# A change to a kernel

A Trainium2 kernel in Tile. Each change is traced through the code before it is run; then its result is given, and at the end why.

## The inputs

From the reference program:

~~~python
D_MODEL = 2048
BATCH = 1
SEQ = 256
DEPTH = 2
PLE_DIM = 256
D_FF = 4 * D_MODEL
EPS = 1e-6
NEG = -1e30
FORCE_BONUS = 1e6
LRU_WIDTH = D_MODEL // 2
LRU_HEADS = 16
LRU_HEAD_DIM = LRU_WIDTH // LRU_HEADS
CONV_WIDTH = 4
LRU_C = 8.0
POOL_WIDTH = D_MODEL // 2
POOL_WINDOWS = (2, 4, 8, 16)
POOL_GROUPS = len(POOL_WINDOWS)
POOL_GROUP_DIM = POOL_WIDTH // POOL_GROUPS
AB_IN = 2 * LRU_WIDTH + POOL_WIDTH
AB_MIX = LRU_WIDTH + POOL_WIDTH
N_HEADS = 16
HEAD_DIM = D_MODEL // N_HEADS
N_KV = 4
HPG = N_HEADS // N_KV
KV_WIDTH = N_KV * HEAD_DIM
CMP_LEN = 32
CMP_STRIDE = 16
CMP_HIDDEN = 512
SEL_LEN = 64
SEL_TOPN = 16
WINDOW = 512
N_BRANCH = 3
Q_BLOCK = 32
C_MIX = N_HEADS * HEAD_DIM
C_IN = C_MIX + 6 * KV_WIDTH + N_BRANCH * N_HEADS
N_EVEN = (DEPTH + 1) // 2
N_ODD = DEPTH // 2
HEAD_DIM_2 = 128
N_HEADS_2 = D_MODEL // HEAD_DIM_2
A_Q_HEADS = N_HEADS_2 // 2
A_KV_HEADS = A_Q_HEADS // 4
A_HALF_WINDOW = 128
B_HEADS = N_HEADS_2 - A_Q_HEADS
C_HEADS = N_HEADS_2
GRID_W = 64
def setup_inputs(seed=0):
    out = dict(first_inputs(seed))
    for name, value in second_inputs(seed + 1).items():
        if name != "x":
            out[name + "_2"] = value
    return out
def setup_inputs(seed=0):
    import zlib
    import numpy as np
    out = dict(_drawn_inputs(seed))
    spreads = {}
    factors = {'ab_conv_b': 3.252,
     'ab_b_rgate': 8.0,
     'ab_b_igate': 6.57,
     'c_cmp_pos_k': 8.0,
     'c_cmp_pos_v': 8.0,
     'ln_ple_g': 7.008,
     'ln_ab_2': 7.061,
     'sink_a_2': 8.0,
     'ln_c_2': 8.0,
     'rpb_c_2': 6.201,
     'ln_f_2': 2.854}
    for name, (base, spread) in spreads.items():
        noise = np.random.default_rng([zlib.crc32(name.encode()), seed]).standard_normal(out[name].shape)
        drawn = base * np.exp(spread * noise) if base else spread * noise
        out[name] = __import__('jax').numpy.asarray(drawn.astype(out[name].dtype))
    for name, factor in factors.items():
        out[name] = (out[name] * factor).astype(out[name].dtype)
    return out
~~~

## The kernel

This version passes the check below. Parts that the changes do not touch are left out, as marked.

~~~python
import numpy as np
import concourse.bass as bass
import concourse.tile as tile
from concourse import mybir
F32 = mybir.dt.float32
F32R = mybir.dt.float32r
AF = mybir.ActivationFunctionType
ALU = mybir.AluOpType
AX = mybir.AxisListType
D = 2048
T = 256
KC = D // 128
NEG = -1e30
NRAW = 6
NHI = 5
NLO = 4
NMM = 3
NEVT = 5
NWARM = 11
FIRST = 384
NPOOL = 8
RAMP = 1
LATE = "late"
GELU_C = 0.044715
GELU_S = 0.7978845608028654
HD_SCALE = 128 ** -0.5
def unit_order(ns, nk, dn, dk, ks=None):
    first = ns[:dn]
    ks = list(range(nk)) if ks is None else ks
    out = [(k, n) for n in first for k in ks[:nk - dk]]
    out += [(k, n) for n in first for k in ks[nk - dk:]]
    out += [(k, n) for n in ns[dn:] for k in ks]
    return out
# ... lines 34 to 37 left out
def ab2_ns():
    out = []
    for kv in range(2):
        out += [8 + kv, 10 + kv] + [4 * kv + j for j in range(4)]
        if kv:
            out += [36 + j for j in range(4)]
    for h in range(8):
        out += [20 + h, 28 + h, 12 + h]
        out += [36 + 4 + h]
    return out + [36 + 12 + j for j in range(4)]
def c2_ns():
    out = []
    for h in range(16):
        out += [16 + h, 32 + h, h]
        if h >= 3:
            out += [48 + h - 3]
    return out + [48 + 13, 48 + 14, 48 + 15]
def first_order(ns, nk, lag1, lag2):
    a, b, c = ns[:3]
    out = []
    for k in range(nk):
        out += [(k, a)] + ([(k, b)] if k < nk - lag1 else []) + ([(k, c)] if k < nk - lag2 else [])
    out += [(k, b) for k in range(nk - lag1, nk)] + [(k, c) for k in range(nk - lag2, nk)]
    return out + [(k, n) for n in ns[3:] for k in range(nk)]
ORDERS = {
    "l0_in": first_order(L0_NS, KC, 5, 10),
    "l0_out": unit_order(list(range(16)), KC, 3, 3, list(range(8, 16)) + list(range(8))),
    "out": unit_order(list(range(16)), KC, 3, 3),
    "ffn": unit_order(list(range(16)), KC, 2, 2),
    "proj": unit_order(list(range(16)), 2, 0, 0),
    "l1_in": unit_order(L1_NS, KC, 3, 2),
    "ab2_in": unit_order(ab2_ns(), KC, 3, 2),
    "c2_in": unit_order(c2_ns(), KC, 2, 2),
}
class Gemm:
    def __init__(self, w, order, rhs, evac, packed=True, pair=False):
        self.packed, self.pair = packed, pair
        self.w, self.rhs, self.evac = w, rhs, evac
        self.units = order
        self.last = {n: i for i, (k, n) in enumerate(order)}
        self.first = {}
        for i, (k, n) in enumerate(order):
            self.first.setdefault(n, i)
        self.ps = {}
        self.fin = None
        self.ready = lambda n: True
        assert len(order) % 16 == 0
        self.slabs = [(self, i) for i in range(len(order) // 16)]
class Builder:
    def __init__(self, tc, a, out, stop=None):
        self.tc, self.nc, self.a, self.out, self.stop = tc, tc.nc, a, out, stop
        self.tasks = []
        self.evacs = []
        self.lates = []
        self.n_open = 0
        self.n_sq = self.t_live = 0
    def mm3(self, out, wh, wl, xh, xl, start=True, stop=True):
        self.mm(out, wh, xh, start, False)
        self.mm(out, wh, xl, False, False)
        self.mm(out, wl, xh, False, stop)
    def mm(self, out, lhsT, rhs, start=True, stop=True):
        self.nc.tensor.matmul(out, lhsT, rhs, start=start, stop=stop)
    def act(self, out, in_, func=AF.Copy, **kw):
        self.nc.scalar.activation(out, in_, func, **kw)
    def tt(self, out, a, b, op):
        self.nc.vector.tensor_tensor(out, a, b, op)
    def stt(self, out, a, s, b, op0, op1):
        self.nc.vector.scalar_tensor_tensor(out, a, s, b, op0, op1)
    def ts(self, out, a, s1, s2=None, op0=ALU.mult, op1=None):
        if op1 is None:
            self.nc.vector.tensor_scalar(out, a, s1, None, op0)
        else:
            self.nc.vector.tensor_scalar(out, a, s1, s2, op0, op1)
    def split(self, dst, src):
        self.act(dst[:, 0:T], src)
        self.lates.append(lambda: self.tt(dst[:, T:2 * T], src, dst[:, 0:T].bitcast(F32), ALU.subtract))
    def comb(self, ps):
        l = self.scr.tile([128, T], F32, name="ev_l", tag="ev_l", bufs=2)
        self.act(l, ps[:, 0:T])
        t = self.scr.tile([128, T], F32, name="ev_t", tag="ev_t", bufs=NEVT)
        self.tt(t, ps[:, T:2 * T], l, ALU.add)
        return t
    def spawn(self, gen):
        t = [gen, None]
        self.tasks.append(t)
        self.step(t)
    def tick(self):
        for t in list(self.tasks):
            self.step(t)
        self.do_evacs()
    def do_evacs(self):
        while self.evacs:
            g, n = self.evacs[0]
            if g.fin is None and not g.ready(n) or g.fin is not None and self.t_live >= NEVT - 2:
                break
            self.evacs.pop(0)
            ps = g.ps.pop(n)
            self.n_open -= 1
            if g.fin is None:
                g.evac(n, ps)
                continue
            t = self.comb(ps)
            if g.ready(n):
                g.fin(n, t)
            else:
                self.t_live += 1
                self.spawn(self.later(g, n, t))
    def later(self, g, n, t):
        yield (lambda: g.ready(n))
        self.t_live -= 1
        g.fin(n, t)
    def late(self):
        while self.lates:
            f = self.lates.pop(0)
            if callable(f):
                f()
            else:
                self.step(f, True)
    def step(self, t, again=False):
        if again or t[1] is None or (t[1] is not LATE and t[1]()):
            try:
                t[1] = next(t[0])
                if t[1] is LATE:
                    self.lates.append(t)
            except StopIteration:
                self.tasks.remove(t)
    def room(self):
        n = 0
        while self.n_open >= NMM:
            self.tick()
            self.late()
            n += 1
            assert n < 100
        self.n_open += 1
    def busy(self):
        return bool(self.evacs or self.tasks or self.lates)
    def drain(self):
        n = 0
        while self.busy():
            self.tick()
            self.late()
            n += 1
            assert n < 1000
    def stream_init(self, stream):
        self.slabs = stream
        self.raw = {}
        self.his, self.los = {}, {}
        self.n_dma = 0
        self.n_split = self.n_hi = 0
        self.pos = 0
    def load(self, upto):
        while self.n_dma < min(upto, 2 * len(self.slabs)):
            g, i = self.slabs[self.n_dma // 2]
            q = self.n_dma % 2
            r = self.rawp.tile([128, 1024], F32, name="raw", tag="raw", bufs=NRAW)
            cuts = (0, FIRST, 1024) if self.n_dma == 0 else (0, 1024)
            for c0, c1 in zip(cuts, cuts[1:]):
                self.nc.sync.dma_start(r[:, c0:c1], g.w[2 * i + q][:, c0:c1])
            self.raw[self.n_dma] = r
            self.n_dma += 1
    def first_piece(self):
        hi = self.his0 = self.splp.tile([128, 1024], F32R, name="whi", tag="whi", bufs=NHI)
        lo = self.los0 = self.splp.tile([128, 1024], F32R, name="wlo", tag="wlo", bufs=NLO)
        r = self.raw[0]
        self.act(hi[:, 0:FIRST], r[:, 0:FIRST])
        self.late()
        self.tt(lo[:, 0:FIRST], r[:, 0:FIRST], hi[:, 0:FIRST].bitcast(F32), ALU.subtract)
    def do_hi(self, upto):
        while self.n_hi < min(upto, 2 * len(self.slabs)):
            j = self.n_hi
            self.load(j + NRAW)
            hi = self.his0 if j == 0 else self.splp.tile([128, 1024], F32R, name="whi", tag="whi", bufs=NHI)
            c = slice(FIRST if j == 0 else 0, 1024)
            self.act(hi[:, c], self.raw[j][:, c])
            self.his[j] = hi
            self.n_hi += 1
    def do_split(self, upto):
        while self.n_split < min(upto, 2 * len(self.slabs)):
            j = self.n_split
            self.do_hi(j + 1)
            lo = self.los0 if j == 0 else self.splp.tile([128, 1024], F32R, name="wlo", tag="wlo", bufs=NLO)
            r = self.raw.pop(j)
            c = slice(FIRST if j == 0 else 0, 1024)
            self.tt(lo[:, c], r[:, c], self.his[j][:, c].bitcast(F32), ALU.subtract)
            self.los[j] = lo
            self.n_split += 1
    def run(self, nslab):
        for s in range(self.pos, self.pos + nslab):
            g, i = self.slabs[s]
            for h in range(2):
                j = 2 * s + h
                if s + 1 < len(self.slabs):
                    g2, i2 = self.slabs[s + 1]
                    if not isinstance(g2, Gemm):
                        g2.prep(i2, h)
                self.do_hi(j + min(NHI, RAMP + 1 + j // 4))
                self.do_split(j + min(NLO, RAMP + j // 4))
                self.tick()
                self.late()
                hi, lo = self.his.pop(j), self.los.pop(j)
                if isinstance(g, Gemm):
                    for u in range(8):
                        ui = i * 16 + h * 8 + u
                        k, n = g.units[ui]
                        x = g.rhs(k)
                        c = slice(u * 128, (u + 1) * 128)
                        st, la = ui == g.first[n], ui == g.last[n]
                        if st and not (g.pair and n % 2):
                            self.room()
                            g.ps[n] = self.psum.tile([128, 512], F32, name="mm", tag="mm", bufs=NMM)
                        if not g.packed:
                            ps = g.ps[n - n % 2][:, (n % 2) * T:(n % 2 + 1) * T] if g.pair else g.ps[n][:, 0:T]
                            self.mm(ps, hi[:, c], x[:, 0:T], start=st, stop=False)
                            self.mm(ps, hi[:, c], x[:, T:2 * T], start=False, stop=False)
                            self.mm(ps, lo[:, c], x[:, 0:T], start=False, stop=la)
                        elif la:
                            ps = g.ps[n]
                            self.mm(ps[:, T:2 * T], lo[:, c], x[:, 0:T], start=False, stop=False)
                            self.mm(ps, hi[:, c], x, start=st, stop=True)
                        else:
                            ps = g.ps[n]
                            self.mm(ps, hi[:, c], x, start=st, stop=False)
                            self.mm(ps[:, T:2 * T], lo[:, c], x[:, 0:T], start=False, stop=False)
                        if la and not (g.pair and n % 2 == 0):
                            self.evacs.append((g, n - 1 if g.pair else n))
                            if u < 6:
                                self.do_evacs()
                else:
                    g.emit(i, h, hi, lo)
        self.pos += nslab
    def norm_begin(self, gcol, dst, eps, delay=3):
        s = self.scr.tile([128, T], F32, name="sumsq", tag="sumsq", bufs=2)
        return dict(g=gcol, dst=dst, eps=eps, sum=s, done=0, rstd=None, delay=delay, more=[])
    def sq_tile(self):
        return self.scr.tile([128, T], F32, name="sq", tag="sq", bufs=4)
    def sq_add(self, acc, x, first, now=False):
        if first:
            self.act(acc, x, AF.Square)
        else:
            q = self.sq_tile()
            self.act(q, x, AF.Square)
            def add():
                self.n_sq -= 1
                self.tt(acc, acc, q, ALU.add)
            self.n_sq += 1
            if self.n_sq > 3 or now:
                add()
            else:
                self.lates.append(add)
    def operand(self, d, h, g):
        self.act(d[:, 0:T], h, AF.Copy, scale=g)
        self.lates.append(lambda: self.stt(d[:, T:2 * T], h, g, d[:, 0:T].bitcast(F32), ALU.mult, ALU.subtract))
    def norm_chunk(self, st, k, src=None):
        h = self.h[:, k, :] if src is None else src
        d, g = st["dst"][k], st["g"][:, k:k + 1]
        self.operand(d, h, g)
        self.sq_add(st["sum"], h, st["done"] == 0)
        st["done"] += 1
        if st["done"] == KC:
            self.spawn(self.norm_end(st))
    def stat(self, accs, out):
        for t in range(2):
            for i, acc in enumerate(accs):
                self.mm(out[:, t:t + 1], acc[:, t * 128:(t + 1) * 128], self.ones[:, 0:1], i == 0, i == len(accs) - 1)
    def rsqrt(self, v):
        y = self.scr.tile([128, 2], F32, name="rs_y", tag="rs_y", bufs=2)
        u = self.scr.tile([128, 2], F32, name="rs_u", tag="rs_u", bufs=2)
        self.nc.gpsimd.tensor_tensor(y, v, self.mhalf, ALU.pow)
        for _ in range(2):
            self.tt(u, y, y, ALU.mult)
            self.tt(u, u, v, ALU.mult)
            self.ts(u, u, -0.5, 1.5, ALU.mult, ALU.add)
            self.tt(y, y, u, ALU.mult)
        return y
    def spread(self, y):
        dg = self.scr.tile([128, T], F32, name="dg", tag="dg", bufs=1)
# ... lines 314 to 317 left out
        ps = self.psum.tile([128, 512], F32, name="sc", tag="sc", bufs=2)
        for t in range(2):
            self.mm(ps[:, t * 128:(t + 1) * 128], self.ones, dg[:, t * 128:(t + 1) * 128])
        yield LATE
        r = self.scr.tile([128, T], F32, name="rstd", tag="rstd", bufs=2)
        self.act(r, ps[:, 0:T])
        return r
    def norm_end(self, st):
        for _ in range(st["delay"]):
            yield
        ps = self.psum.tile([128, 512], F32, name="sc", tag="sc", bufs=2)
        self.stat([st["sum"]] + st["more"], ps)
        yield LATE
        v = self.scr.tile([128, 2], F32, name="rs_v", tag="rs_v", bufs=2)
        self.ts(v, ps[:, 0:2], 1.0 / D, st["eps"], ALU.mult, ALU.add)
        y = self.rsqrt(v)
        st["rstd"] = yield from self.spread(y)
    def residual(self, n, t, nxt):
        self.tt(self.h[:, n, :], self.h[:, n, :], t, ALU.add)
        if nxt is not None:
            self.norm_chunk(nxt, n)
    def tok_major(self, v, dst, exact=True):
        yield
        ps = self.psum.tile([128, 512], F32, name="sc", tag="sc", bufs=2)
        for t in range(2):
            self.nc.tensor.transpose(ps[:, t * 128:(t + 1) * 128], v[:, t * 128:(t + 1) * 128], self.ident)
        yield LATE
        if exact:
            self.split(dst, ps[:, 0:T])
        else:
            self.act(dst, ps[:, 0:T])
    def gelu_parts(self, x, n, pool, tag="ge_u"):
        u = pool.tile([128, n], F32, name="ge_u", tag=tag, bufs=2)
        self.act(u, x, AF.Square)
        self.stt(u, u, 1.0 / GELU_C, x, ALU.add, ALU.mult)
        self.act(u, u, AF.Tanh, scale=GELU_S * GELU_C)
        return u
    def l0_setup(self, p):
        self.p0 = p
        a, nc = self.a, self.nc
        self.icnt = p.tile([128, 4, 16], F32, name="icnt")
        nc.scalar.dma_start(self.icnt, a["pool_icnt"])
        self.a_all = p.tile([128, 4, T], F32, name="a_all", tag="a_all", bufs=1)
        self.v_all = p.tile([128, 4, T], F32, name="v_all", tag="v_all", bufs=1)
        self.i_all = p.tile([128, 4, T], F32, name="i_all", tag="i_all", bufs=1)
# ... lines 363 to 366 left out
        def sm(name):
            return p.tile([128, 8], F32, name=name)
        ab, e, s, s2, acc = sm("sp_ab"), sm("sp_e"), sm("sp_s"), sm("sp_s2"), sm("sp_acc")
        g = nc.gpsimd
        def ptt(o, x, y, op):
            g.tensor_tensor(o, x, y, op)
        def pts(o, x, s1, op, s2=None, op2=None):
            if op2 is None:
                g.tensor_scalar(o, x, s1, None, op)
            else:
                g.tensor_scalar(o, x, s1, s2, op, op2)
        self.act(ab, lam, AF.Abs)
        self.act(e, ab, AF.Exp, scale=-1.0)
        self.ts(s, e, 2.0, op0=ALU.add)
        nc.vector.reciprocal(s, s)
# ... lines 382 to 397 left out
    def l0_fin(self, n, t):
        rstd = self.norm["rstd"]
        p = self.p0
        if n < 8:
            xc = p.tile([128, 3 + T], F32, name="xc", tag="xc", bufs=3)
            self.nc.gpsimd.memset(xc[:, 0:3], 0.0)
            self.tt(xc[:, 3:], t, rstd, ALU.mult)
            self.lru_live += 1
            self.spawn(self.lru(n, xc))
        elif n >= 16:
            u = p.tile([128, 16 + T], F32, name="u", tag="u", bufs=3)
            self.nc.gpsimd.memset(u[:, 0:16], 0.0)
            self.tt(u[:, 16:], t, rstd, ALU.mult)
            c = n - 16
            self.us[c] = u
            if c % 2:
                self.spawn(self.pool_group(c // 2, self.us.pop(c - 1), self.us.pop(c)))
        else:
            g = p.tile([128, T], F32, name="gt", tag="gt", bufs=3)
            self.nc.gpsimd.tensor_tensor(g, t, rstd, ALU.mult)
            self.gt_live += 1
            self.spawn(self.lru_out(n - 8, g))
    def l0_room(self, n):
        return self.lru_live < 3 if n < 8 else n >= 16 or self.gt_live < 3
    def lru(self, c, xc):
        p = self.p0
        cv = p.tile([128, T], F32, name="cv", tag="cv", bufs=3)
        gw = p.tile([128, 2, 128], F32, name="gw", tag="gw", bufs=3)
        self.nc.sync.dma_start(gw, self.a["lru_gates"][c])
        s = slice(c, c + 1)
        self.act(cv, xc[:, 0:T], AF.Identity, scale=self.vec("cw0")[:, s], bias=self.vec("cb")[:, s])
        yield LATE
        for k in range(1, 4):
            self.stt(cv, xc[:, k:k + T], self.vec(f"cw{k}")[:, s], cv, ALU.mult, ALU.add)
        yield
        yield
        for _ in range(1 if c >= 4 else 0):
            yield
        yield (lambda: self.out_n >= 4 * (c // 4))
        ps = self.psum.tile([128, 512], F32, name="sc", tag="sc", bufs=2)
        self.mm(ps[:, 0:T], gw[:, 0, :], cv)
        self.mm(ps[:, T:2 * T], gw[:, 1, :], cv)
        yield LATE
        q = c % 4
        th = p.tile([128, T], F32, name="th_r", tag="th_r", bufs=2)
        ti = p.tile([128, T], F32, name="th_i", tag="th_i", bufs=2)
# ... lines 444 to 446 left out
        self.act(av, th, AF.Exp, scale=self.nsp[:, s], bias=self.nsp[:, s])
        self.act(th, th, AF.Tanh, scale=self.psp[:, s], bias=self.psp[:, s])
        a2 = p.tile([128, T], F32, name="a2", tag="a2", bufs=2)
# ... lines 450 to 465 left out
    def lru_out(self, c, g):
        yield (lambda: self.hl[c] is not None)
        th = self.gelu_parts(g, T, self.p0)
        yield
        self.stt(g, th, 1.0, g, ALU.add, ALU.mult)
        self.stt(g, g, 0.5, self.hl[c], ALU.mult, ALU.mult)
        self.split(self.y[c], g)
        self.out_n += 1
        self.gt_live -= 1
        yield LATE
    def pool_group(self, g, u0, u1):
        p = self.p0
        pw = p.tile([128, 4, 128], F32, name="pw", tag="pw", bufs=2)
        self.nc.sync.dma_start(pw, self.a["pool_w"][g])
        ds = []
        for u in (u0, u1):
            cur, lo = u, 0
            for lev in range(g + 1):
                sh = 1 << lev
                lo += sh
                nx = p.tile([128, 16 + T], F32, name="pl", tag="pl", bufs=2)
                (self.nc.gpsimd if u is u0 else self.nc.vector).tensor_tensor(nx[:, lo:], cur[:, lo:], cur[:, lo - sh:16 + T - sh], ALU.add)
                cur = nx
            d = p.tile([128, T], F32, name="pd", tag="pd", bufs=2)
# ... lines 490 to 496 left out
        ps = self.psum.tile([128, 512], F32, name="sc", tag="sc", bufs=2)
# ... lines 498 to 507 left out
    def l1_setup(self, p):
        self.p1 = p
        self.kv = {}
        self.cmpT = [p.tile([128, 4, T], F32, name=n, tag="cmpT", bufs=2) for n in ("kcT", "vcT")]
        self.kv3 = []
        self.kcmp = self.vcmp = self.gates = None
        self.done1 = self.sc1 = 0
        self.bias1 = {}
        self.bias1_load(0)
        nc = self.nc
        self.pos_kv = p.tile([128, 2, 32], F32, name="pos_kv")
        self.st2 = p.tile([128, 60], F32, name="st2")
        self.valid = p.tile([128, 2], F32, name="cvalid")
        nc.scalar.dma_start(self.pos_kv, self.a["cmp_pos"])
        nc.scalar.dma_start(self.st2, self.a["st2"])
        nc.scalar.dma_start(self.valid, self.a["cmp_valid"])
    def l1_fin(self, n, t):
        rstd = self.norm["rstd"]
        p = self.p1
        if n < 16:
            d = p.tile([128, T], F32, name="qf", tag="qf", bufs=3)
            self.stt(d, t, HD_SCALE, rstd, ALU.mult, ALU.mult)
            q = p.tile([128, 512], F32R, name="q", tag="q", bufs=3)
# ... lines 531 to 535 left out
        elif n < 40:
            w, g = divmod(n - 24, 4)
            d = p.tile([128, T], F32, name="kvt", tag="kvt", bufs=3)
            self.tt(d, t, rstd, ALU.mult)
            if w % 2:
                v = p.tile([128, 2, 128], F32, name="vtok", tag=f"vtok{w}", bufs=3)
                self.spawn(self.l1_v(g, w, d, v))
            else:
                if g == 3 and not self.kv3:
                    self.kv3 = [p.tile([128, 2, T], F32R, name="kv3", tag="cmpT", bufs=2) for _ in range(2)]
# ... lines 546 to 550 left out
        else:
            gt = p.tile([128, T], F32, name="kvt", tag="kvt", bufs=3)
            self.tt(gt, t, rstd, ALU.mult)
            self.spawn(self.l1_gates(gt))
    def l1_room(self, n):
        if n < 16:
            return self.sc1 > n - 3
        if 24 <= n < 40 and (n - 24) // 4 % 2:
            return self.done1 >= 4 * ((n - 24) % 4 - 2)
        return True
    def l1_v(self, g, w, d, v):
        yield
        yield
        yield from self.tok_major(d, v, False)
        self.kv[g, w] = v
    def l1_gates(self, gt):
        self.act(gt, gt, AF.Tanh, scale=0.5)
# ... lines 568 to 571 left out
        ps = self.psum.tile([128, 512], F32, name="sc", tag="sc", bufs=2)
# ... lines 573 to 575 left out
        gates = self.p1.tile([128, 16, 3, 2], F32, name="gates")
# ... lines 577 to 581 left out
    class Compress:
        def __init__(self, b, w, which):
            self.b, self.w, self.which = b, w, which
            self.slabs = [(self, i) for i in range(8)]
            self.ps = None
            self.st = {}
        def prep(self, i, h):
# ... lines 589 to 591 left out
            blk = p.tile([128, 2, 60], F32, name="blk", tag="kvt", bufs=3)
            st = p.tile([128, 2, 128], F32R, name="bst", tag="bst", bufs=3)
# ... lines 594 to 601 left out
        def emit(self, i, h, hi, lo):
            b = self.b
            st = self.st.pop((i, h))
            for q in range(2):
                l = i * 4 + h * 2 + q
                if l == 0:
                    b.room()
                    self.ps = b.psum.tile([128, 512], F32, name="mm", tag="mm", bufs=NMM)
# ... lines 610 to 614 left out
        def finish(self):
            b, p = self.b, self.b.p1
            yield LATE
            cs = p.tile([128, 512], F32, name="cs", tag="P1", bufs=2)
            w2 = p.tile([128, 4, 128], F32, name="w2", tag="PT1", bufs=2)
# ... lines 620 to 624 left out
            ps = b.psum.tile([128, 512], F32, name="sc", tag="sc", bufs=2)
# ... lines 626 to 628 left out
            x = p.tile([128, 240], F32, name="cx", tag="P1", bufs=2)
# ... lines 630 to 636 left out
            ps = b.psum.tile([128, 512], F32, name="sc", tag="sc", bufs=2)
            if self.which == 0:
# ... lines 639 to 641 left out
                d = p.tile([128, 60], F32, name="kcmp")
                b.act(d, ps[:, 0:60])
                b.kcmp = d
            else:
# ... lines 646 to 650 left out
                d = p.tile([15, 4, 128], F32, name="vcmp")
                b.act(d, ps[0:15, :])
                b.vcmp = d
    def bias1_load(self, h):
        b = self.p1.tile([128, 414], F32, name="biash", tag="biash", bufs=2)
        self.nc.sync.dma_start(b, self.a["nsa_bias"][h])
        self.bias1[h] = b
    def nsa_head(self, h, q, qf):
# ... lines 659 to 665 left out
        P = p.tile([128, 768], F32, name="P1", tag="P1", bufs=2)
        pc = p.tile([128, 30], F32, name="pc1", tag="pc1", bufs=2)
        mx = p.tile([128, 6], F32, name="mx1", tag="mx1", bufs=2)
        den = p.tile([128, 6], F32, name="den1", tag="den1", bufs=2)
        P = [P[:, 0:256].rearrange("p (b k) -> p b k", b=2), P[:, 256:768].rearrange("p (b k) -> p b k", b=2)]
        kh, kl = self.kv[g, 0]
        for t in range(2):
            n = 128 * (t + 1)
            sc = self.psum.tile([128, 512], F32, name="sc", tag="sc", bufs=2)
# ... lines 675 to 703 left out
        pct = p.tile([15, T], F32, name="pct", tag="pct", bufs=2)
        for br in range(2):
            ps = self.psum.tile([128, 512], F32, name="pt", tag="pt", bufs=2)
# ... lines 707 to 712 left out
        for br in range(2):
            pt = p.tile([128, 384], F32, name="PT1", tag="PT1", bufs=2)
# ... lines 715 to 719 left out
        o = self.psum.tile([128, T], F32, name="pv", tag="pv", bufs=1)
# ... lines 721 to 728 left out
    def attn_setup(self, p):
        self.p2 = p
        self.nsink = p.tile([128, 8], F32, name="nsink")
        self.ts(self.nsink, self.vec("sink"), -1.0)
        self.o2 = {}
        self.z2 = {}
    def bias_load(self, h, src):
        b = self.p2.tile([128, 512], F32, name="bias2", tag="bias2", bufs=2)
        self.nc.sync.dma_start(b, src[h])
        self.biases[h] = b
    def attn_head(self, h, q, k, v, bias_src, sink, vready):
# ... lines 740 to 747 left out
        sc = self.psum.tile([128, 512], F32, name="sc", tag="sc", bufs=2)
# ... lines 749 to 752 left out
        P = p.tile([128, 512], F32, name="P2", tag="P2", bufs=2)
        mx = p.tile([128, 2], F32, name="mx2", tag="mx2", bufs=2)
        den = p.tile([128, 2], F32, name="den2", tag="den2", bufs=2)
# ... lines 756 to 772 left out
        ps = self.psum.tile([128, 512], F32, name="pt", tag="pt", bufs=2)
# ... lines 774 to 778 left out
        pt = p.tile([128, 2, 512], F32R, name="PT2", tag="PT2", bufs=2)
# ... lines 780 to 783 left out
        o = self.psum.tile([128, T], F32, name="pv", tag="pv", bufs=1)
# ... lines 785 to 788 left out
        ot = p.tile([128, T], F32, name="o2", tag="o2", bufs=6)
# ... lines 790 to 792 left out
    def v2_make(self, key, d):
        v = self.p2.tile([128, 512], F32R, name="v2", tag="v2", bufs=3)
        yield from self.tok_major(d, v)
        self.vs2[key] = v
    def z_out(self, h, z):
        th = self.p2.tile([128, T], F32, name="zth", tag="zth", bufs=2)
        self.act(th, z, AF.Tanh, scale=0.5)
        yield LATE
        self.stt(z, th, 1.0, z, ALU.add, ALU.mult)
        yield (lambda: h in self.o2)
        self.stt(z, z, 0.5, self.o2.pop(h), ALU.mult, ALU.mult)
        self.split(self.y[h], z)
        self.z_done += 1
        yield LATE
    def put2(self, t, tag, bufs, scale=None):
        d = self.p2.tile([128, T], F32, name=tag, tag=tag, bufs=bufs)
        if scale is None:
            self.tt(d, t, self.norm["rstd"], ALU.mult)
        else:
            self.stt(d, t, scale, self.norm["rstd"], ALU.mult, ALU.mult)
        return d
    def put2s(self, t, tag, bufs, scale=None):
        d = self.put2(t, "v2t", 2, scale)
        q = self.p2.tile([128, 512], F32R, name=tag, tag=tag, bufs=bufs)
        self.split(q, d)
        return q
    def ab2_fin(self, n, t):
        if n < 8 or 12 <= n < 20:
# ... lines 821 to 825 left out
            sink = h if h < 8 else None
            self.spawn(self.attn_head(h, q, self.ks2[key], lambda: self.vs2[key], self.a["ab_bias"], sink,
                                      lambda: key in self.vs2))
        elif n < 10 or 20 <= n < 28:
            self.ks2[("a", n - 8) if n < 10 else ("b", n - 20)] = self.put2s(t, "k2", 3)
        elif n < 12 or n < 36:
            d = self.put2(t, "v2t", 2)
            self.spawn(self.v2_make(("a", n - 10) if n < 12 else ("b", n - 28), d))
        else:
            z = self.put2(t, "z2", 5)
            self.spawn(self.z_out(n - 36, z))
    def c2_fin(self, n, t):
        w, h = divmod(n, 16)
        if w == 0:
            q = self.put2s(t, "q2", 3, HD_SCALE)
            self.spawn(self.attn_head(h, q, self.ks2[h], lambda: self.vs2[h], self.a["c_bias"], None,
                                      lambda: h in self.vs2))
        elif w == 1:
            self.ks2[h] = self.put2s(t, "k2", 3)
        elif w == 2:
            d = self.put2(t, "v2t", 2)
            self.spawn(self.v2_make(h, d))
        else:
            z = self.put2(t, "z2", 5)
            self.spawn(self.z_out(h, z))
    def up_fin(self, hid):
        def f(n, t):
            self.tt(t, t, self.norm["rstd"], ALU.mult)
            self.stt(t, t, 0.0, t, ALU.max, ALU.mult)
            self.split(hid[n], t)
        return f
    def vec(self, name):
        o, n = VEC[name]
        return self.vecs[:, o:o + n]
    def phase(self, tasks_name, nslab):
        self.run(nslab)
    def build(self):
        from contextlib import ExitStack
        tc, nc, a = self.tc, self.nc, self.a
        with ExitStack() as ctx:
            const = ctx.enter_context(tc.tile_pool(name="const", bufs=1))
            self.scr = ctx.enter_context(tc.tile_pool(name="scr", bufs=2))
            self.rawp = ctx.enter_context(tc.tile_pool(name="rawp", bufs=NRAW))
            self.splp = ctx.enter_context(tc.tile_pool(name="splp", bufs=NHI))
            self.psum = ctx.enter_context(tc.tile_pool(name="psum", bufs=1, space=bass.MemoryType.PSUM))
            self.h = const.tile([128, KC, T], F32, name="h")
            bufA = [const.tile([128, 512], F32R, name=f"A{k}") for k in range(KC)]
            bufB = [const.tile([128, 512], F32R, name=f"B{k}") for k in range(KC)]
            self.ident = const.tile([128, 128], F32, name="ident")
            self.ones = const.tile([128, 128], F32, name="ones")
            self.mhalf = const.tile([128, 2], F32, name="mhalf")
            self.vecs = const.tile([128, VEC_N], F32, name="vecs")
            def gemm(name, order, rhs, fin, packed=True):
                g = Gemm(a[name], ORDERS[order], lambda k, r=rhs: r[k], None, packed)
                g.fin = fin
                return g
            seq = []
            gl0 = gemm("w_l0_in", "l0_in", bufA, self.l0_fin)
            gl0o = gemm("w_l0_out", "l0_out", bufB, None)
            bufs = [bufA, bufB]
            def ffn(i, X, Hd):
                gs = []
                for g in range(4):
                    gs.append(Gemm(a[f"w_up{i}"][g], ORDERS["ffn"], lambda k, r=X: r[k], None))
                    gs.append(Gemm(a[f"w_dn{i}"][g], ORDERS["ffn"], lambda k, r=Hd: r[k], None))
                return gs
            f0 = ffn(0, bufA, bufB)
            pj0 = Gemm(a["w_proj0"], ORDERS["proj"], lambda k: self.px[k], None, False, True)
            gt0 = gemm("w_gate0", "ffn", bufA, None, False)
            gl1 = gemm("w_l1_in", "l1_in", bufB, self.l1_fin)
            cmpk, cmpv = Builder.Compress(self, a["w_cmp"][0], 0), Builder.Compress(self, a["w_cmp"][1], 1)
            gl1o = gemm("w_l1_out", "out", bufA, None)
            f1 = ffn(1, bufB, bufA)
            pj1 = Gemm(a["w_proj1"], ORDERS["proj"], lambda k: self.px[k], None, False, True)
            gt1 = gemm("w_gate1", "ffn", bufB, None, False)
            gab = gemm("w_ab2_in", "ab2_in", bufA, self.ab2_fin)
            gabo = gemm("w_ab2_out", "out", bufB, None)
            gc = gemm("w_c2_in", "c2_in", bufA, self.c2_fin)
            gco = gemm("w_c2_out", "out", bufB, None)
            l1 = gl1.slabs[:6]
            cs = cmpk.slabs + cmpv.slabs
            for i, s in enumerate(gl1.slabs[6:]):
                l1.append(s)
                if i < len(cs):
                    l1.append(cs[i])
            stream = gl0.slabs + gl0o.slabs
            for g in f0:
                stream = stream + g.slabs
            stream = stream + pj0.slabs + gt0.slabs + l1 + gl1o.slabs
            for g in f1:
                stream = stream + g.slabs
            stream = stream + pj1.slabs + gt1.slabs + gab.slabs + gabo.slabs + gc.slabs + gco.slabs
            self.stream_init(stream)
            nc.sync.dma_start(self.vecs, a["vecs"])
# ... lines 920 to 925 left out
            warm = const.tile([128, 2], F32, name="warm")
            self.act(warm, self.ones[:, 0:2], AF.Exp)
            ps = self.psum.tile([128, 512], F32, name="sc", tag="sc", bufs=2)
            for i in range(NWARM):
                self.mm(ps[:, 0:128], self.ones, self.ones)
            def load_p(i, p):
                self.px = [p.tile([128, 512], F32R, name=f"px{k}") for k in range(2)]
                t = p.tile([128, 2, T], F32, name="pT")
                nc.sync.dma_start(t, a["pT"][i])
                for k in range(2):
                    self.split(self.px[k], t[:, k, :])
            def set_ready(g, st, more=None):
                g.ready = lambda n: st["rstd"] is not None and (more is None or more(n))
            def mlp(i, X, st, nxt_g, nxt_eps, gs, p):
                self.norm = st
                hid = bufB if X is bufA else bufA
                for g in gs[0::2]:
                    g.fin = self.up_fin(hid)
                    set_ready(g, st)
                nst = {}
                for j, g in enumerate(gs[1::2]):
                    if j < 3:
                        g.fin = lambda n, t: self.residual(n, t, None)
                    else:
                        g.fin = lambda n, t: self.residual(n, t, nst["s"])
                for j, g in enumerate(gs):
                    if j == 1:
                        load_p(i, p)
                    if j == 7:
                        nst["s"] = self.norm_begin(self.vec(nxt_g), X, nxt_eps)
                    self.run(16)
                return nst["s"]
            def ple(i, st, pj, gt, done, p, last):
                proj = p.tile([128, KC, T], F32, name="proj")
                def pe(n, ps):
                    self.act(proj[:, n:n + 2, :], ps.rearrange("p (a b) -> p a b", a=2))
                def ge(n, ps):
                    t = self.scr.tile([128, T], F32, name="ev_t", tag="ev_t", bufs=NEVT)
                    self.tt(t, ps[:, 0:T], st["rstd"], ALU.mult)
                    self.act(t, t, AF.Tanh, scale=0.5)
                    self.spawn(ge2(n, t))
                def ge2(n, t):
                    yield
                    self.stt(t, t, 1.0, proj[:, n, :], ALU.add, ALU.mult)
                    hn = self.h[:, n, :]
                    self.stt(hn, t, 0.5, hn, ALU.mult, ALU.add)
                    done(n)
                pj.evac = pe
                gt.evac = ge
                set_ready(gt, st)
                self.run(2)
                self.run(16)
                while self.evacs or self.lates or not last():
                    self.tick()
                    self.late()
            st = self.norm_begin(self.vec("g_mix0"), bufA, 1e-6)
            self.norm = st
            set_ready(gl0, st, self.l0_room)
            self.y = bufB
            pacc = self.scr.tile([128, T], F32, name="sumsq", tag="sumsq", bufs=2)
            def square(k):
                hk = self.h[:, k, :]
                if k < NPOOL:
                    self.act(pacc if k == 0 else (q := self.sq_tile()), hk, AF.Square)
                    if k:
                        nc.gpsimd.tensor_tensor(pacc, pacc, q, ALU.add)
                else:
                    self.sq_add(st["sum"], hk, k == NPOOL)
            def squares():
                yield
                yield
                for k in range(NPOOL, KC):
                    square(k)
                    if k % 2:
                        yield
                st["more"].append(pacc)
                yield from self.norm_end(st)
            with tc.tile_pool(name="l0", bufs=1) as p:
                for k in range(KC):
                    if k in (1, 3, 6, 9, 12):
                        self.do_split(k // 3 + 1)
                    self.operand(bufA[k], self.h[:, k, :], self.vec("g_mix0")[:, k:k + 1])
                    if k == 0:
                        self.first_piece()
                    self.late()
                    if 3 <= k < NPOOL + 3:
                        square(k - 3)
                self.spawn(squares())
                self.l0_setup(p)
                self.run(24)
                nst = self.norm_begin(self.vec("g_mlp0"), bufA, 1e-6)
                gl0o.fin = lambda n, t: self.residual(n, t, nst)
                self.run(3)
                assert not [t for t in self.tasks]
            self.run(13)
            with tc.tile_pool(name="ple0", bufs=1) as p:
                nst = mlp(0, bufA, nst, "g_ple0", 1e-6, f0, p)
                n1 = self.norm_begin(self.vec("g_mix1"), bufB, 1e-6, 4)
                ple(0, nst, pj0, gt0, lambda n: self.norm_chunk(n1, n), p, lambda: n1["done"] == KC)
            self.norm = n1
            set_ready(gl1, n1, self.l1_room)
            self.y = bufA
            with tc.tile_pool(name="l1", bufs=1) as p:
                self.l1_setup(p)
                self.run(len(l1))
                nst = self.norm_begin(self.vec("g_mlp1"), bufB, 1e-6)
                gl1o.fin = lambda n, t: self.residual(n, t, nst)
                self.run(2)
                self.drain_tasks()
            self.run(14)
            pp = tc.tile_pool(name="ple1", bufs=1)
            p = pp.__enter__()
            nst = mlp(1, bufB, nst, "g_ple1", 1e-6, f1, p)
            s1 = self.scr.tile([128, T], F32, name="sumsq", tag="sumsq", bufs=2)
            na = self.norm_begin(self.vec("g_ab2"), bufA, 1e-5)
            cnt = [0]
            fin = {}
            def last_ple(n):
                hn = self.h[:, n, :]
                if cnt[0] == 0:
                    self.act(s1, hn, AF.Square)
                else:
                    q = self.sq_tile()
                    self.act(q, hn, AF.Square)
                    nc.gpsimd.tensor_tensor(s1, s1, q, ALU.add)
                self.act(hn, hn, AF.Copy, scale=self.vec("g_fin")[:, n:n + 1])
                self.operand(bufA[n], hn, na["g"][:, n:n + 1])
                self.sq_add(na["sum"], hn, cnt[0] == 0)
                cnt[0] += 1
                if cnt[0] == KC:
                    self.spawn(double_norm())
            def double_norm():
                for _ in range(5):
                    yield
                ps = self.psum.tile([128, 512], F32, name="sc", tag="sc", bufs=2)
                self.stat([s1], ps)
                self.stat([na["sum"]], ps[:, 2:4])
                yield LATE
                v = self.scr.tile([128, 2], F32, name="rs_v", tag="rs_v", bufs=2)
                self.ts(v, ps[:, 0:2], 1.0 / D, 1e-6, ALU.mult, ALU.add)
                m2 = self.scr.tile([128, 2], F32, name="rs_m", tag="rs_m", bufs=1)
                self.ts(m2, ps[:, 2:4], 1.0 / D)
                y1 = self.rsqrt(v)
                v2 = self.scr.tile([128, 2], F32, name="rs_v", tag="rs_v", bufs=2)
                self.tt(m2, m2, y1, ALU.mult)
                self.tt(m2, m2, y1, ALU.mult)
                self.ts(v2, m2, 1e-5, op0=ALU.add)
                y2 = self.rsqrt(v2)
                self.tt(y2, y2, y1, ALU.mult)
                na["rstd"] = yield from self.spread(y2)
                r1 = yield from self.spread(y1)
                for k in range(KC):
                    yield
                    self.tt(self.h[:, k, :], self.h[:, k, :], r1, ALU.mult)
                fin["ok"] = True
            ple(1, nst, pj1, gt1, last_ple, p, lambda: cnt[0] == KC)
            pp.__exit__(None, None, None)
            self.norm = na
            set_ready(gab, na)
            self.y = bufB
            with tc.tile_pool(name="b2", bufs=1) as p:
                self.attn_setup(p)
                self.ks2, self.vs2 = {}, {}
                self.started2 = self.done2 = self.z_done = 0
                self.biases = {}
                self.bias_load(0, a["ab_bias"])
                self.run(52)
                nst = self.norm_begin(self.vec("g_c2"), bufA, 1e-5)
                gabo.fin = lambda n, t: self.residual(n, t, nst)
                self.run(16)
                self.norm = nst
                set_ready(gc, nst)
                self.ks2, self.vs2 = {}, {}
                self.started2 = self.done2 = self.z_done = 0
                self.bias_load(0, a["c_bias"])
                self.run(64)
                s = self.scr.tile([128, T], F32, name="sumsq", tag="sumsq", bufs=2)
                c2 = [0]
                def last(n, t):
                    self.residual(n, t, None)
                    hn = self.h[:, n, :]
                    self.sq_add(s, hn, c2[0] == 0)
                    c2[0] += 1
                    self.act(hn, hn, AF.Copy, scale=self.vec("g_f2")[:, n:n + 1])
                gco.fin = last
                self.run(16)
                self.drain()
            ps = self.psum.tile([128, 512], F32, name="sc", tag="sc", bufs=2)
            self.stat([s], ps)
            v = self.scr.tile([128, 2], F32, name="rs_v", tag="rs_v", bufs=2)
# ... lines 1116 to 1119 left out
            try:
                while True:
                    next(sp)
            except StopIteration as e:
# ... lines 1124 to 1130 left out
    def drain_tasks(self):
        n = 0
        while self.tasks:
            self.tick()
            self.late()
            n += 1
            assert n < 1000
VEC = {}
VEC_N = 0
# ... lines 1140 to 1144 left out
def _slabs(w, order):
    k, n = w.shape
    if n % 128:
        w = np.concatenate([w, np.zeros((k, 128 - n % 128), w.dtype)], axis=1)
        n = w.shape[1]
    b = w.reshape(k // 128, 128, n // 128, 128)
    kk = np.array([u[0] for u in order])
    nn = np.array([u[1] for u in order])
    t = b[kk, :, nn, :]
    s = t.reshape(len(order) // 8, 8, 128, 128).transpose(0, 2, 1, 3)
    return np.ascontiguousarray(s.reshape(len(order) // 8, 128, 1024))
def _cols(v):
    return np.ascontiguousarray(v.reshape(-1, 128).T)
# ... lines 1158 to 1162 left out
    def qmajor(b):
        return b.reshape(2, 128, T).transpose(1, 0, 2).reshape(128, 2 * T)
# ... lines 1165 to 1167 left out
    mult = (np.abs(rel) <= 64).astype(int) + (rel % 4 == 0) + (rel % 16 == 0)
# ... lines 1169 to 1188 left out
def _layout(i):
    f = np.float32
    i = {k: np.asarray(v) for k, v in i.items()}
    o = _consts()
    o["xT"] = np.ascontiguousarray(i["x"][0].T.reshape(KC, 128, T).transpose(1, 0, 2))
    o["pT"] = np.ascontiguousarray(i["p"][:, 0].transpose(0, 2, 1).reshape(2, 2, 128, T).transpose(0, 2, 1, 3))
    o["w_l0_in"] = _slabs(i["ab_w_in"][0], ORDERS["l0_in"])
# ... lines 1196 to 1240 left out
def kernel(**inputs):
# ... lines 1242 to 1245 left out
    aps = {n: nc.dram_tensor(n, v.shape, mybir.dt.from_np(v.dtype), kind="ExternalInput").ap() for n, v in arrays.items()}
    out = nc.dram_tensor("out_0_dram", (128, KC, T), F32, kind="ExternalOutput").ap()
# ... lines 1248 to 1254 left out
~~~

## The check

Each version is built for the chip and then run in the instruction-level simulator with its race detector on. The run must end, and the outputs must be finite and agree with the reference within bounds. A version can fail by a data race, a semaphore race, a deadlock, NaN or inf, wrong values, a read of memory that it has not written, or a refusal by the build. The simulator fills memory that was never written with NaN and refuses most reads of bytes that still belong to an earlier tile. Tile gives a tile its slot at its first write; tiles of one tag take their slots in the order in which the code first writes them, while other ready work may be reordered; a deadlock over slots is found when the kernel is built. The race detector takes semaphore waits and drains, with what follows from them, as order. Queue order serves between TensorE's matmuls and transposes, except in the row-tile case below; on another engine it does not order a compute instruction's write after an earlier compute instruction's read, whatever the distance. It also counts as data races, when nothing orders them, two engines on one PSUM bank and 32-partition quadrant, reads included; two matmuls from different row tiles of one tiling mode into one bank and quadrant; and two Pool instructions in which different Q7 cores both read or both write the same 16 partitions, the cores being counted from each operand's start partition. A wait on an engine's compute instruction covers its earlier compute instructions. Most reads of SBUF or PSUM bytes last written under another tensor's name are refused, padding included.

## Change 1, to the kernel above

~~~diff
--- before.py
+++ after.py
@@ -19,6 +19,7 @@
 NWARM = 11
 FIRST = 384
 NPOOL = 8
+DN = 4
 RAMP = 1
 LATE = "late"
 GELU_C = 0.044715
@@ -80,6 +81,7 @@
             self.first.setdefault(n, i)
         self.ps = {}
         self.fin = None
+        self.slow = False
         self.ready = lambda n: True
         assert len(order) % 16 == 0
         self.slabs = [(self, i) for i in range(len(order) // 16)]
@@ -122,6 +124,7 @@
         self.tasks.append(t)
         self.step(t)
     def tick(self):
+        self.n_fin = 0
         for t in list(self.tasks):
             self.step(t)
         self.do_evacs()
@@ -137,13 +140,14 @@
                 g.evac(n, ps)
                 continue
             t = self.comb(ps)
-            if g.ready(n):
+            if g.ready(n) and not (g.slow and self.t_live):
                 g.fin(n, t)
             else:
                 self.t_live += 1
                 self.spawn(self.later(g, n, t))
     def later(self, g, n, t):
-        yield (lambda: g.ready(n))
+        yield (lambda: g.ready(n) and self.n_fin < (1 if g.slow else 9))
+        self.n_fin += 1
         self.t_live -= 1
         g.fin(n, t)
     def late(self):
@@ -295,6 +299,20 @@
         st["done"] += 1
         if st["done"] == KC:
             self.spawn(self.norm_end(st))
+    def norm_chunk_slow(self, st, k):
+        h, q, first = self.h[:, k, :], self.sq_tile(), st["done"] == 0
+        d, g = st["dst"][k], st["g"][:, k:k + 1]
+        self.act(d[:, 0:T], h, AF.Copy, scale=g)
+        self.act(st["sum"] if first else q, h, AF.Square)
+        st["done"] += 1
+        yield
+        yield LATE
+        self.stt(d[:, T:2 * T], h, g, d[:, 0:T].bitcast(F32), ALU.mult, ALU.subtract)
+        if not first:
+            self.tt(st["sum"], st["sum"], q, ALU.add)
+        st["slow"] = st.get("slow", 0) + 1
+        if st["slow"] == KC:
+            self.spawn(st.get("end", self.norm_end)(st))
     def stat(self, accs, out):
         for t in range(2):
             for i, acc in enumerate(accs):
@@ -969,12 +987,13 @@
                     self.stt(t, t, 1.0, proj[:, n, :], ALU.add, ALU.mult)
                     hn = self.h[:, n, :]
                     self.stt(hn, t, 0.5, hn, ALU.mult, ALU.add)
-                    done(n)
+                    yield
+                    yield from done(n)
                 pj.evac = pe
                 gt.evac = ge
                 set_ready(gt, st)
                 self.run(2)
-                self.run(16)
+                self.run(18)
                 while self.evacs or self.lates or not last():
                     self.tick()
                     self.late()
@@ -1021,13 +1040,13 @@
             with tc.tile_pool(name="ple0", bufs=1) as p:
                 nst = mlp(0, bufA, nst, "g_ple0", 1e-6, f0, p)
                 n1 = self.norm_begin(self.vec("g_mix1"), bufB, 1e-6, 4)
-                ple(0, nst, pj0, gt0, lambda n: self.norm_chunk(n1, n), p, lambda: n1["done"] == KC)
+                ple(0, nst, pj0, gt0, lambda n: self.norm_chunk_slow(n1, n), p, lambda: n1.get("slow") == KC)
             self.norm = n1
             set_ready(gl1, n1, self.l1_room)
             self.y = bufA
             with tc.tile_pool(name="l1", bufs=1) as p:
                 self.l1_setup(p)
-                self.run(len(l1))
+                self.run(len(l1) - 2)
                 nst = self.norm_begin(self.vec("g_mlp1"), bufB, 1e-6)
                 gl1o.fin = lambda n, t: self.residual(n, t, nst)
                 self.run(2)
@@ -1048,14 +1067,11 @@
                     q = self.sq_tile()
                     self.act(q, hn, AF.Square)
                     nc.gpsimd.tensor_tensor(s1, s1, q, ALU.add)
+                cnt[0] += 1
                 self.act(hn, hn, AF.Copy, scale=self.vec("g_fin")[:, n:n + 1])
-                self.operand(bufA[n], hn, na["g"][:, n:n + 1])
-                self.sq_add(na["sum"], hn, cnt[0] == 0)
-                cnt[0] += 1
-                if cnt[0] == KC:
-                    self.spawn(double_norm())
-            def double_norm():
-                for _ in range(5):
+                yield from self.norm_chunk_slow(na, n)
+            def double_norm(na):
+                for _ in range(DN):
                     yield
                 ps = self.psum.tile([128, 512], F32, name="sc", tag="sc", bufs=2)
                 self.stat([s1], ps)
@@ -1078,10 +1094,12 @@
                     yield
                     self.tt(self.h[:, k, :], self.h[:, k, :], r1, ALU.mult)
                 fin["ok"] = True
-            ple(1, nst, pj1, gt1, last_ple, p, lambda: cnt[0] == KC)
+            na["end"] = double_norm
+            ple(1, nst, pj1, gt1, last_ple, p, lambda: na.get("slow") == KC)
             pp.__exit__(None, None, None)
             self.norm = na
             set_ready(gab, na)
+            gab.slow = True
             self.y = bufB
             with tc.tile_pool(name="b2", bufs=1) as p:
                 self.attn_setup(p)
@@ -1089,7 +1107,7 @@
                 self.started2 = self.done2 = self.z_done = 0
                 self.biases = {}
                 self.bias_load(0, a["ab_bias"])
-                self.run(52)
+                self.run(50)
                 nst = self.norm_begin(self.vec("g_c2"), bufA, 1e-5)
                 gabo.fin = lambda n, t: self.residual(n, t, nst)
                 self.run(16)
~~~

### Trace

1. The hunks, in order.
- `DN = 4`: the delay of `double_norm`, formerly 5.
- `Gemm.slow`, `n_fin` in `tick`, `do_evacs` and `later`: pacing of `fin`; touches tag `ev_t` (5 slots).
- `norm_chunk_slow`: new generator; touches tag `sq` (4 slots), `sumsq`, `bufA`/`bufB` halves.
- `ge2`: one more `yield`, then `yield from done(n)`.
- `ple`: `run(16)` becomes `run(18)`, so two slabs of the next gemm run inside `ple`.
- `ple(0)` uses the slow chunk; `run(len(l1) - 2)`.
- `last_ple` becomes a generator; `double_norm(na)` is reached through `na["end"]`.
- `gab.slow = True`; `run(50)`.

2. Slab totals. `pj` has 32 units, 2 slabs; `gt` has 256 units, 16 slabs. The extra 2 slabs are taken back by `len(l1) - 2` and `50`. The stream position after those two runs is unchanged. The first two `l1` slabs are `gl1` slabs, and their look-ahead slabs 1 and 2 are `Gemm`, so `prep` is not called early.

3. Which units run early? `l1_in` is `unit_order(L1_NS, KC, 3, 2)`: three outputs with k 0..13 first, 42 units. The 32 early units are output a with k 0..13, output b with k 0..13, output c with k 0..3. No last unit is among them, so nothing joins `self.evacs`. `ab2_in` has the same (3, 2) shape. No `fin` or `ready` of `gl1` or `gab` is called before `set_ready` and the setup functions.

4. Are the operands written before those matmuls? `gt0` uses `ffn` order: outputs 0 and 1 take the first 32 units, then each output n takes 16 units, one slab. Number halves from the start of `gt`: output n ≥ 2 has its last unit at u = 7 of half 2n+1, so `if u < 6` does not evacuate it.
- Half 2n+2: `tick` ends in `do_evacs`; `ge` runs, `ge2` stops at its first `yield`.
- Half 2n+3: the two `stt` update `h`, then the new `yield`.
- Half 2n+4: `norm_chunk_slow` writes `d[:, 0:T]` and the square, first `yield`.
- Half 2n+5: `yield LATE` puts the task in `lates`; `self.late()` in the same half writes `d[:, T:2 * T]` before the matmuls of that half.

Chunk 13 is complete in half 31, chunk 14 in half 33, chunk 15 in half 35. Halves 32..35 are the early ones. Unit ui = k for output a: k 0..7 in half 32, k 8..13 in half 33. All of k ≤ 13 are written by half 31. Chunks 14 and 15 are first read at units 42 onward, half 37. The matmul reads follow their writes in traced order.

5. Buffer reuse. `gt0` reads `bufA` while the chunks write `bufB`; `gt1` reads `bufB` while the chunks write `bufA`. `bufB` in `ple(0)` was last read by the final down gemm, finished before `pj0`. The destination is free in both cases.

6. PSUM tag `mm`, 3 slots. Half 32: `do_evacs` pops `gt` output 15 provided `st["rstd"]` is set, which happened long before, so `n_open` is 0. Output a opens at ui 0, b at ui 14, c at ui 28: `n_open` reaches 3, and `room()` never loops. Three slots for three groups.

7. The exit loop. `n1["slow"]` reaches 16 in the `late()` of half 35, and `spawn(self.norm_end)(st)` takes its first delay step. After `run(18)` the `while` sees empty `evacs`, empty `lates` and `last()` true. The last read of `proj` is traced in half 33, inside the pool's scope.

8. Tag `sq` in `norm_chunk_slow`. For the first chunk `q` is created and never written: `self.act(st["sum"] if first else q, ...)`. Tile gives a slot at first write, so this tile takes none. Whether the builder objects to a tile without accesses, the Trainium skill does not say; this stays an open risk. Other chunks hold `q` one tick. In `last_ple` a second `q` is read at once by GpSimd. Early on, outputs 0 and 1 (and up to one more) may be evacuated together once `rstd` is ready: three chunks in one tick need 0+0 for the first (its `q` is unwritten), then 2+2, four tiles. The GpSimd ones release without waiting on any later `sq` write, so four slots suffice.

9. `first` and the sum. Chunk 0 writes `st["sum"]` in its first step; any add comes a tick later, in `late()`. `st["done"]` is incremented before the first `yield`, so exactly one chunk is first. `norm_end` is spawned after the sixteenth chunk's add. In `last_ple`, `cnt[0]` is incremented before `yield from`, so `s1` also has one first writer. `hn` is scaled by `g_fin` before both operand halves and the square, as before.

10. Tag `sumsq`, 2 slots. In `ple(1)` first writes go `nst` sum, `s1`, `na["sum"]`. `s1` and `na["sum"]` are first written after `ge`, which needs `nst["rstd"]`, so the `stat` on `nst` sum is already traced and its slot is released.

11. Tag `ev_t`, 5 slots, in `ple`. `t` is last read in half 2n+3, as before the change; the added `yield` comes after it.

12. Timing of `rstd` for `gl1`. `norm_end` with delay 4 starts in half 35: yields in 35, 36, 37, 38; `stat` in 39, then `spread`, partly left out. Outputs a, b, c finish at units 43, 45, 47 in half 37 (u = 3, 5, 7): a and b are combined at once, `t_live` 2; c in half 38, `t_live` 3. Further evacuations stop at `t_live >= NEVT - 2`. If outputs d, e, f held all three `mm` slots, `room()` would tick until the tasks progress. `later` waits on `ready`, so `fin` never sees `rstd` None.

13. Slow `gab`. `double_norm` is spawned in half 35, `stat` follows after four yields. Once `na["rstd"]` is set, one `later` per tick passes `n_fin < 1`, the oldest first since `tasks` keeps order. A newly combined tile with `t_live` nonzero is queued behind them; its predicate is tested at a later tick. `fin` order therefore equals unit order, so `self.ks2[key]` exists before its q head. When `t_live` is 0, `fin` runs directly. The head code and part of `ab2_fin` are left out, so the slot counts of `q2`, `k2`, `v2` under this pacing cannot be traced; spacing the `fin` calls lowers simultaneous use. `n_fin` is set in `tick`, and predicates run only from `tick`.

14. Rescale of `h` by `r1`: 16 ticks after the spreads, about half 60, well before `gabo` residuals 100 halves later. `rstd` tag: `nst` rstd was last read in half 32, so `na` and `r1` have two slots; `r1` is released after the loop. No new engine or operand kind appears, and space does not grow.

15. Weighing. No certain fault follows from the printed lines. The riskiest new access is the early matmul read of `bufB[13]`/`bufA[13]`, closed by the `yield LATE` write in half 31 and by `unit_order(..., 3, 2)` deferring k 14 and 15 to half 37. Open risks, in order: the unwritten `sq` tile at build, then a slot cycle in the unseen head code under the new timing. The forecast is a pass.

Verdict before the run: it passes the check (chance of passing: 72 in 100).

### Result

The version passed the check.

## Why change 1 passed

A near version deadlocked:

~~~text
DeadlockException: Deadlock detected!
Tile raw_23895 (needed by I-23896, InstDMACopy from kernel.py::196) is waiting for a slot of tag 'raw' (without tag= or offset=, a tile's tag is its name) of pool 'rawp' (bufs=6); all of that tag's slots are held by raw_23670, raw_23700, raw_23727, raw_23788, raw_23811, raw_23841.
Tile v2t_23862 (needed by I-23863, InstTensorScalarPtr from kernel.py::106) is waiting for a slot of tag 'v2t' (without tag= or offset=, a tile's tag is its name) of pool 'b2' (bufs=2); all of that tag's slots are held by v2t_23847, v2t_23854.
[cut]
~~~

From that version to this one:

~~~diff
--- before.py
+++ after.py
@@ -82,4 +82,5 @@
         self.ps = {}
         self.fin = None
+        self.slow = False
         self.ready = lambda n: True
         assert len(order) % 16 == 0
@@ -124,4 +125,5 @@
         self.step(t)
     def tick(self):
+        self.n_fin = 0
         for t in list(self.tasks):
             self.step(t)
@@ -139,5 +141,5 @@
                 continue
             t = self.comb(ps)
-            if g.ready(n):
+            if g.ready(n) and not (g.slow and self.t_live):
                 g.fin(n, t)
             else:
@@ -145,5 +147,6 @@
                 self.spawn(self.later(g, n, t))
     def later(self, g, n, t):
-        yield (lambda: g.ready(n))
+        yield (lambda: g.ready(n) and self.n_fin < (1 if g.slow else 9))
+        self.n_fin += 1
         self.t_live -= 1
         g.fin(n, t)
@@ -1097,4 +1100,5 @@
             self.norm = na
             set_ready(gab, na)
+            gab.slow = True
             self.y = bufB
             with tc.tile_pool(name="b2", bufs=1) as p:
~~~

The weak spot is tag `v2t` (`bufs=2` in the message), written by every `put2s` and by the V path. `ab2_in` begins with outputs 8, 10, 0. The change moves the `stat` of `double_norm` from about `gab` half 4 to half 7, after those three finish in half 5. They park in `later`.

In the near version `yield (lambda: g.ready(n))` frees all three in one tick. The first tile is still to be read by the deferred subtract in `split`, the second by the transposes in `tok_major` a tick later, the third by another deferred subtract; in the same tick `do_evacs` can send output 1, once combined, straight to `fin`, which requests a fourth. The message fits: `v2t_23862` waits, through I-23863 (likely the scaled `stt` in `put2`, a q head), on `v2t_23847` and `v2t_23854`, likely the tiles of K and of output 0. The 7 numbers between these two fit the tiles and instructions of K (4) and V (3), and the 8 before `v2t_23862` fit a q head (4) and a `comb` (4); the V tile is not among the holders. `raw_23895` is likely stalled downstream. The rest of the cycle is cut.

The rule comes from the code and the message: two `v2t` slots bear no such burst. `self.n_fin < (1 if g.slow else 9)` with `gab.slow = True` passes one `later` per tick, so `late()` reads the K tile before the third write. `not (g.slow and self.t_live)` queues newer outputs behind. On the chip: not run.

The trace in hindsight. The forecast was right. Step 13 came closest, with one `later` per tick in unit order, but it named `q2`, `k2`, `v2` and missed `v2t`, whose `put2(t, "v2t", 2, scale)` is printed; "lowers simultaneous use" was a guess over left-out head code. Step 4 holds on recount: chunk 13 is complete in half 31, and k 14 is first read in half 37. Step 14 is false in "100 halves later": `gabo` starts at half 32 + 104 = 136, about 76 after half 60. Steps 12 and 14 rested on the partly left-out `spread`. The result settles both open doubts: the build accepts the unwritten `sq` tile, and no slot cycle forms under the pacing.

To carry over. When a change delays the value that parked `fin` calls wait on, list the calls released in the same tick and count their tiles per tag against `bufs`, including tiles whose last read is deferred to `late()` or a later tick.
